# Splitting the streamed gate and up expert weight loads into two half-tile DMAs with earlier slot release

A Trainium2 kernel in raw Bass, reviewed for correctness before it was run.

## The reference

~~~python
import math
import jax, jax.numpy as jnp
from jax import lax
import numpy as np
D_MODEL = 1024
BATCH = 1
SEQ = 512
DEPTH = 1
HEAD_DIM = 64
DIL_GROUPS = ((128, 1), (512, 4), (2048, 16))
HEADS_PER_GROUP = 4
N_HEADS_A = HEADS_PER_GROUP * len(DIL_GROUPS)
MAX_WINDOW = 2048
N_HEADS_B = 8
QBLOCK = 128
REL_BUCKETS = 32
REL_MAX_DIST = 2048
N_EXPERTS = 64
TOP_K = 8
D_EXPERT = 256
D_SHARED = 256
ROUTE_SCALE = 2.5
TOKEN_BLOCK = 128
EPS = 1e-6
WIDTH_A = 3 * N_HEADS_A * HEAD_DIM
WIDTH_B = 3 * N_HEADS_B * HEAD_DIM
D_IN = WIDTH_A + WIDTH_B + N_HEADS_B
OUT_A = HEADS_PER_GROUP * HEAD_DIM
OUT_B = N_HEADS_B * HEAD_DIM
kernel_name = "hybrid_dilated_fox_moe_block"
def rmsnorm(x, g):
    xf = x.astype(jnp.float32)
    y = xf * lax.rsqrt(jnp.mean(xf * xf, axis=-1, keepdims=True) + EPS)
    return (y * g.astype(jnp.float32)).astype(x.dtype)
def rel_bucket(dist):
    max_exact = REL_BUCKETS // 2
    n = jnp.maximum(dist.astype(jnp.float32), 1.0)
    large = max_exact + (jnp.log(n / max_exact) / math.log(REL_MAX_DIST / max_exact)
                         * (REL_BUCKETS - max_exact)).astype(jnp.int32)
    large = jnp.minimum(large, REL_BUCKETS - 1)
    return jnp.where(dist < max_exact, dist, large)
def swiglu(x, w_g, w_u, w_d):
    return (jax.nn.silu(x @ w_g) * (x @ w_u)) @ w_d
def dilated_attention(q, k, v, rel_bias):
    b, _, s, dh = q.shape
    pad = ((0, 0), (0, 0), (MAX_WINDOW, 0), (0, 0))
    k_pad = jnp.pad(k, pad)
    v_pad = jnp.pad(v, pad)
    groups = []
    for g, (w, d) in enumerate(DIL_GROUPS):
        hs = slice(g * HEADS_PER_GROUP, (g + 1) * HEADS_PER_GROUP)
        offs = d * jnp.arange(w // d + 1, dtype=jnp.int32)
        bias = rel_bias[rel_bucket(offs)][:, hs].T.astype(jnp.float32)
        groups.append((q[:, hs], k_pad[:, hs], v_pad[:, hs], offs, bias))
    def block(n):
        t = n * QBLOCK + jnp.arange(QBLOCK, dtype=jnp.int32)
        outs, lses = [], []
        for qg, kg_all, vg_all, offs, bias in groups:
            q_blk = lax.dynamic_slice_in_dim(qg, n * QBLOCK, QBLOCK, axis=2)
            pos = t[:, None] - offs[None, :]
            idx = pos + MAX_WINDOW
            kg = kg_all[:, :, idx]
            vg = vg_all[:, :, idx]
            sc = jnp.einsum('bhqd,bhqjd->bhqj', q_blk, kg).astype(jnp.float32)
            sc = sc + bias[None, :, None, :]
            sc = jnp.where((pos >= 0)[None, None], sc, -jnp.inf)
            lse = jax.nn.logsumexp(sc, axis=-1)
            p = jnp.exp(sc - lse[..., None])
            outs.append(jnp.einsum('bhqj,bhqjd->bhqd', p.astype(vg.dtype), vg))
            lses.append(lse)
        wgt = jax.nn.softmax(jnp.stack(lses, 0), axis=0)
        o = jnp.sum(jnp.stack(outs, 0).astype(jnp.float32) * wgt[..., None], axis=0)
        return o.astype(q.dtype)
    o = lax.map(block, jnp.arange(s // QBLOCK))
    return o.transpose(1, 0, 3, 2, 4).reshape(b, s, OUT_A)
def forgetting_attention(q, k, v, cum_logf):
    b, _, s, dh = q.shape
    kpos = jnp.arange(s, dtype=jnp.int32)
    def block(n):
        t = n * QBLOCK + jnp.arange(QBLOCK, dtype=jnp.int32)
        q_blk = lax.dynamic_slice_in_dim(q, n * QBLOCK, QBLOCK, axis=2)
        c_q = lax.dynamic_slice_in_dim(cum_logf, n * QBLOCK, QBLOCK, axis=2)
        sc = jnp.einsum('bhqd,bhkd->bhqk', q_blk, k).astype(jnp.float32)
        sc = sc + c_q[..., None] - cum_logf[:, :, None, :]
        sc = jnp.where((t[:, None] >= kpos[None, :])[None, None], sc, -jnp.inf)
        p = jax.nn.softmax(sc, axis=-1)
        return jnp.einsum('bhqk,bhkd->bhqd', p.astype(v.dtype), v)
    o = lax.map(block, jnp.arange(s // QBLOCK))
    return o.transpose(1, 0, 3, 2, 4).reshape(b, s, OUT_B)
def moe_ffn(h, w_router, router_bias, w_gate_e, w_up_e, w_down_e, w_gate_s, w_up_s, w_down_s):
    n, d = h.shape
    scores = jax.nn.sigmoid(h.astype(jnp.float32) @ w_router.astype(jnp.float32))
    _, top_idx = lax.top_k(scores + router_bias.astype(jnp.float32), TOP_K)
    top_s = jnp.take_along_axis(scores, top_idx, axis=-1)
    top_w = top_s / jnp.sum(top_s, axis=-1, keepdims=True) * ROUTE_SCALE
    gates = jnp.sum(jax.nn.one_hot(top_idx, N_EXPERTS, dtype=jnp.float32) * top_w[..., None], axis=1)
    gates = gates.astype(h.dtype)
    def block(args):
        xb, gb = args
        hg = jnp.einsum('td,edf->tef', xb, w_gate_e)
        hu = jnp.einsum('td,edf->tef', xb, w_up_e)
        hmid = jax.nn.silu(hg) * hu * gb[..., None]
        return jnp.einsum('tef,efd->td', hmid, w_down_e)
    nb = n // TOKEN_BLOCK
    routed = lax.map(block, (h.reshape(nb, TOKEN_BLOCK, d), gates.reshape(nb, TOKEN_BLOCK, N_EXPERTS)))
    return routed.reshape(n, d) + swiglu(h, w_gate_s, w_up_s, w_down_s)
def setup_inputs(seed: int = 0) -> dict:
    key = jax.random.key(seed)
    ks = jax.random.split(key, 24)
    nrm = lambda k, shape, scale: jax.random.normal(k, shape, jnp.float32) * scale
    D = D_MODEL
    return {
        "x": nrm(ks[0], (BATCH, SEQ, D), 1.0),
        "g_mix": 1.0 + nrm(ks[1], (D,), 0.02),
        "w_in": nrm(ks[2], (D, D_IN), D ** -0.5),
        "q_norm_a": 1.0 + nrm(ks[3], (HEAD_DIM,), 0.02),
        "k_norm_a": 1.0 + nrm(ks[4], (HEAD_DIM,), 0.02),
        "q_norm_b": 1.0 + nrm(ks[5], (HEAD_DIM,), 0.02),
        "k_norm_b": 1.0 + nrm(ks[6], (HEAD_DIM,), 0.02),
        "rel_bias": nrm(ks[7], (REL_BUCKETS, N_HEADS_A), 0.5),
        "b_forget": 3.0 + nrm(ks[8], (N_HEADS_B,), 0.5),
        "w_gate": nrm(ks[9], (D, 2 * D), D ** -0.5),
        "b_gate": nrm(ks[10], (2 * D,), 0.02),
        "w_proj_a": nrm(ks[11], (OUT_A, D), OUT_A ** -0.5),
        "w_proj_b": nrm(ks[12], (OUT_B, D), OUT_B ** -0.5),
        "w_out": nrm(ks[13], (D, D), D ** -0.5),
        "g_ffn": 1.0 + nrm(ks[14], (D,), 0.02),
        "w_router": nrm(ks[15], (D, N_EXPERTS), D ** -0.5),
        "router_bias": nrm(ks[16], (N_EXPERTS,), 0.01),
        "w_gate_e": nrm(ks[17], (N_EXPERTS, D, D_EXPERT), D ** -0.5),
        "w_up_e": nrm(ks[18], (N_EXPERTS, D, D_EXPERT), D ** -0.5),
        "w_down_e": nrm(ks[19], (N_EXPERTS, D_EXPERT, D), D_EXPERT ** -0.5),
        "w_gate_s": nrm(ks[20], (D, D_SHARED), D ** -0.5),
        "w_up_s": nrm(ks[21], (D, D_SHARED), D ** -0.5),
        "w_down_s": nrm(ks[22], (D_SHARED, D), D_SHARED ** -0.5),
    }
def reference(x, g_mix, w_in, q_norm_a, k_norm_a, q_norm_b, k_norm_b, rel_bias, b_forget,
              w_gate, b_gate, w_proj_a, w_proj_b, w_out, g_ffn, w_router, router_bias,
              w_gate_e, w_up_e, w_down_e, w_gate_s, w_up_s, w_down_s):
    b, s, d = x.shape
    scale = HEAD_DIM ** -0.5
    for _ in range(DEPTH):
        h = rmsnorm(x, g_mix)
        proj = h @ w_in
        pa = proj[..., :WIDTH_A].reshape(b, s, 3, N_HEADS_A, HEAD_DIM)
        pb = proj[..., WIDTH_A:WIDTH_A + WIDTH_B].reshape(b, s, 3, N_HEADS_B, HEAD_DIM)
        f_logit = proj[..., WIDTH_A + WIDTH_B:]
        qa = (rmsnorm(pa[:, :, 0], q_norm_a) * scale).transpose(0, 2, 1, 3)
        ka = rmsnorm(pa[:, :, 1], k_norm_a).transpose(0, 2, 1, 3)
        va = pa[:, :, 2].transpose(0, 2, 1, 3)
        y_a = dilated_attention(qa, ka, va, rel_bias)
        qb = (rmsnorm(pb[:, :, 0], q_norm_b) * scale).transpose(0, 2, 1, 3)
        kb = rmsnorm(pb[:, :, 1], k_norm_b).transpose(0, 2, 1, 3)
        vb = pb[:, :, 2].transpose(0, 2, 1, 3)
        log_f = jax.nn.log_sigmoid(f_logit.astype(jnp.float32) + b_forget.astype(jnp.float32))
        cum_logf = jnp.cumsum(log_f, axis=1).transpose(0, 2, 1)
        y_b = forgetting_attention(qb, kb, vb, cum_logf)
        gates = jax.nn.sigmoid(h @ w_gate + b_gate)
        merged = gates[..., :d] * (y_a @ w_proj_a) + gates[..., d:] * (y_b @ w_proj_b)
        x = x + merged @ w_out
        h2 = rmsnorm(x, g_ffn).reshape(b * s, d)
        ffn = moe_ffn(h2, w_router, router_bias, w_gate_e, w_up_e, w_down_e,
                      w_gate_s, w_up_s, w_down_s)
        x = x + ffn.reshape(b, s, d)
    return x
_drawn_inputs = setup_inputs
def setup_inputs(seed=0):
    import zlib
    import numpy as np
    out = dict(_drawn_inputs(seed))
    spreads = {}
    factors = {'q_norm_a': 3.041,
     'k_norm_a': 3.919,
     'b_gate': 5.398,
     'q_norm_b': 2.934,
     'k_norm_b': 2.737}
    for name, (base, spread) in spreads.items():
        noise = np.random.default_rng([zlib.crc32(name.encode()), seed]).standard_normal(out[name].shape)
        drawn = base * np.exp(spread * noise) if base else spread * noise
        out[name] = __import__('jax').numpy.asarray(drawn.astype(out[name].dtype))
    for name, factor in factors.items():
        out[name] = (out[name] * factor).astype(out[name].dtype)
    return out
~~~

## The kernel before

This version passed the check below.

Parts that the change does not touch are left out, as marked.

~~~python
import math
from contextlib import ExitStack
import numpy as np
import concourse.bass as bass
from concourse import mybir
P = 128
HEAD_DIM = 64
DIL_GROUPS = ((128, 1), (512, 4), (2048, 16))
HEADS_PER_GROUP = 4
REL_BUCKETS, REL_MAX_DIST = 32, 2048
TOP_K = 8
ROUTE_SCALE = 2.5
EPS = 1e-6
MASKED = -1e30
NEVER = -3e38
SLOTS = 96
DMA_ENGINES = 16
QUAD = 4
WARM_UP = 56
NO_TOKEN = 1024
SEQ = 512
DIST = SEQ + P
def layer(nc, x, g_mix, w_in, q_norm_a, k_norm_a, q_norm_b, k_norm_b, rel_bias, b_forget, w_gate, b_gate,
          w_proj_a, w_proj_b, w_out, g_ffn, w_router, router_bias, w_gate_e, w_up_e, w_down_e,
          w_gate_s, w_up_s, w_down_s, consts, bias_table, out):
    f32, bf16, i32, u32 = mybir.dt.float32, mybir.dt.bfloat16, mybir.dt.int32, mybir.dt.uint32
    ALU, ACT, AX = mybir.AluOpType, mybir.ActivationFunctionType, mybir.AxisListType
    E, D, F = w_gate_e.shape
    N = x.shape[1]
    x_rows, out_rows = x[0], out[0]
    NT, ND, NF = N // P, D // P, F // P
    HG = HEADS_PER_GROUP
    NG = len(DIL_GROUPS)
    HA, HB = HG * NG, b_forget.shape[0]
    WA, WB = HA * HEAD_DIM, HB * HEAD_DIM
    COLS = 512
    HALF = ND // 2
    RING = ND + HALF
    ROUNDS = -(-N // SLOTS)
    SH = NT
    ITEMS = SH + E
    hn_dram = nc.dram_tensor("hn_dram", [N, D], f32, kind="Internal").ap()
    vec_dram = nc.dram_tensor("vec_dram", [HA, DIST], f32, kind="Internal")
    negc_dram = nc.dram_tensor("negc_dram", [HB, N], f32, kind="Internal").ap()
    share_dram = nc.dram_tensor("share_dram", [HG, NG, N], f32, kind="Internal")
    in_chunks = [("qk", 0, COLS), ("qk", COLS, COLS), ("qk", 2 * COLS, COLS), ("va", 2 * WA, HG * HEAD_DIM),
                 ("va", 2 * WA + HG * HEAD_DIM, COLS), ("qb", 3 * WA, WB), ("kb", 3 * WA + WB, WB), ("vb", 3 * WA + 2 * WB, WB)]
    NIN = len(in_chunks)
    NCHUNK = NIN + 2 * D // COLS
    A_UNITS, B_UNITS, G_UNITS = 5 * NT, NIN * NT, NIN * NT + 2 * D // P
    O_UNITS = G_UNITS + D // COLS * NT
    unit_kind = lambda n: in_chunks[n // NT][0] if n < B_UNITS else "gate"
    makes_qk = lambda n: 0 <= n < B_UNITS and unit_kind(n) in ("qk", "qb", "kb")
    WITH_FORGET, BY_RESIDUE = 3, 4
    UA, UB = HG // 2 * NT, HB // 2 * NT
# ... lines 56 to 97 left out
    with ctx:
        def sb(name, shape, dt=f32):
            return ctx.enter_context(nc.sbuf_tensor(name, shape, dt))
        def sem(name):
            return ctx.enter_context(nc.semaphore(name))
# ... lines 103 to 125 left out
        KB = 256
        with ExitStack() as view_ctx:
            wpb_low, gu_more, _, xT_parts, _, gu_parts = (view_ctx.enter_context(nc.sbuf_tensor(name, [P, kb * KB], dt)) for name, kb, dt in (
# ... lines 129 to 132 left out
        with ExitStack() as split_ctx:
            hT_hi, hT_lo, w_hi = (split_ctx.enter_context(nc.sbuf_tensor(name, [P, blocks, N], mybir.dt.float32r))
                                  for name, blocks in (("hT_hi", ND), ("hT_lo", ND), ("w_hi", RING)))
        arena_x = sb("arena_x", [P, 56 * KB])
        def at(kb, cols):
# ... lines 138 to 168 left out
        WP_AHEAD = 4
        ring_hi, ring_lo = (t[:, 0:HALF, :].rearrange("p b c -> p (b c)") for t in (w_hi, w_lo))
        wp_hi = [r[:, i * 6 * P:(i + 1) * 6 * P].rearrange("p (j c) -> p j c", j=6) for r in (ring_hi, ring_lo) for i in range(2)]
        yT_hi = [r[:, 12 * P:16 * P] for r in (ring_hi, ring_lo)] + [gu_parts[:, (8 + 2 * j) * KB:(10 + 2 * j) * KB] for j in range(4)]
# ... lines 173 to 182 left out
        h2T = at(96, ND * N).rearrange("p (j t) -> p j t", j=ND)
        wgu = [at(k, 2 * ND * F).rearrange("p (g j c) -> p g j c", g=2, j=ND) for k in (40, 121, 153, 0)]
        wd = [at(k, NF * D).rearrange("p (j c) -> p j c", j=NF) for k in (56, 137, 169, 64)]
        y = [at(24 + 4 * i, D) for i in range(2)]
# ... lines 187 to 193 left out
        CHUNKS = 4
        PER = ND // CHUNKS
# ... lines 196 to 207 left out
        bank = [ctx.enter_context(nc.psum_tensor(f"bank{i}", [P, 512], f32)) for i in range(8)]
# ... lines 209 to 244 left out
        logits_psum, scores_sig, mask_ready, counts_psum, routed = (
            sem(n) for n in ("logits_psum", "scores_sig", "mask_ready", "counts_psum", "routed"))
        w_in_sem = [[sem(f"w_slot{n}_{k}") for k in "gud"] for n in range(4)]
        onehot_ready, idx_psum, idx_ready, idx_kept = sem("onehot_ready"), sem("idx_psum"), sem("idx_ready"), sem("idx_kept")
        gathered = [sem(f"gathered{i}") for i in range(4)]
        gffn_in, gu_hi_ready, gu_lo_ready, gu_part, xT_hi_ready, xT_split = (
            sem(n) for n in ("gffn_in", "gu_hi_ready", "gu_lo_ready", "gu_part", "xT_hi_ready", "xT_split"))
        xT_psum, gu_psum, silu_ready = sem("xT_psum"), sem("gu_psum"), sem("silu_ready")
        mid_ready, midT_psum, midT_hi, midT_ready = sem("mid_ready"), sem("midT_psum"), sem("midT_hi"), sem("midT_ready")
# ... lines 254 to 263 left out
        def turned_rows(c):
            return psT[c][:].rearrange("p (j s) -> p j s", j=HALF)
        def these_rows(k):
            return (lambda t: t) if isinstance(k, int) and k == 0 else held
# ... lines 268 to 278 left out
        def raw_of(c, j):
            return raw[j // HALF + (2 if c >= NCHUNK else 0)][:, j % HALF, 0:chunk_cols(c)]
        def split_of(t, c, j):
            return t[:, (ND * c + j + (HALF if c >= NCHUNK else 0)) % RING, 0:chunk_cols(c)]
        def in_token_order(g, by_token, by_tile):
            by_tile = by_tile.rearrange("p (r m) -> p r m", r=NT)[:, :, ::-1]
            return by_token.rearrange("p (m r) -> p r m" if g else "p (r m) -> p r m", r=NT), by_tile
        def to_split(n):
            c, t = n // NT + 1, n % NT
            if c == NCHUNK or c >= NCHUNK + D // COLS:
                return []
            return [(c, j) for j in ({0: (0, 1), 1: (2, 3), NT - 1: range(HALF, ND)}.get(t, ()))]
        def columns_of(m):
            return slice(m * P, (m + 1) * P)
        def yT_of(k):
            return yTa[k] if k < 2 else yTb[:, k - 2, :]
        block = ctx.enter_context(nc.Block())
        @block.sync
        def _(sp):
            def load_x(t):
                sp.dma_start(xin[t], x_rows[t * P:(t + 1) * P, :]).then_inc(x_in[t], 16)
            def load_half(c, i):
                cols = in_chunks[c][2] if c < NIN else COLS
                if c < NIN:
                    src = w_in[:, in_chunks[c][1]:in_chunks[c][1] + cols].rearrange("(p j) c -> p j c", p=P)
                elif c < NCHUNK:
                    src = w_gate[:, (c - NIN) * COLS:(c - NIN + 1) * COLS].rearrange("(p j) c -> p j c", p=P)
                else:
                    src = w_out[:, (c - NCHUNK) * COLS:(c - NCHUNK + 1) * COLS].rearrange("(j p) c -> p j c", p=P)
                if c != NCHUNK:
                    after(sp, split_lo, ND * (c - 1) + HALF * (i + 1) if c else 0)
                sp.dma_start(raw[i + (2 if c >= NCHUNK else 0)][:, :, 0:cols], src[:, i * HALF:(i + 1) * HALF, :]).then_inc(chunk_in[i], 16)
                if c == WITH_FORGET:
                    c0 = 3 * WA + 3 * WB
                    src = w_in[:, c0:c0 + HB].rearrange("(p j) c -> p j c", p=P)
                    sp.dma_start(raw[i][:, :, cols:cols + HB], src[:, i * HALF:(i + 1) * HALF, :]).then_inc(chunk_in[i], 16)
            def load_chunk(c):
                for i in range(2):
# ... lines 317 to 326 left out
            sp.dma_start(bforget[:], b_forget.rearrange("(h o) -> h o", o=1)).then_inc(forget_in, 16)
            for c, g in enumerate((q_norm_a, k_norm_a, q_norm_b, k_norm_b)):
                for half in range(2):
                    sp.dma_start(gains[half * HEAD_DIM:(half + 1) * HEAD_DIM, c:c + 1], g.rearrange("(d o) -> d o", o=1)).then_inc(gains_in, 16)
            load_chunk(1)
            sp.dma_start(bgateT[:], b_gate).then_inc(small_in, 16)
# ... lines 333 to 341 left out
            for g in range(NG):
                c0, c1, d0 = ((0, 2 * P, N - 2 * P), (2 * P, 3 * P, 0), (3 * P, 4 * P, 0))[g]
                sp.dma_start(bias_a[:, :, c0:c1], bass.AP(vec_dram, g * HG * DIST + d0, [[1, P], [DIST, HG], [1, c1 - c0]])).then_inc(bias_in, 16)
            for c in range(4, NIN):
                load_chunk(c)
# ... lines 347 to 359 left out
            for w in range(2):
                for h in range(2):
                    src = bass.AP(share_dram, (2 * w + h) * NG * N, [[0, HEAD_DIM], [N, NG], [1, N]])
                    sp.dma_start(share_b[h * HEAD_DIM:(h + 1) * HEAD_DIM, w], src).then_inc(share_in[w], 16)
            load_half(NCHUNK - 1, 1)
            sp.wait_ge(combined, 2)
            for j in range(2):
                sp.dma_start(wpa[j], w_proj_a[j * P:(j + 1) * P, :]).then_inc(proj_in, 16)
            sp.wait_ge(split_lo, ND * NCHUNK)
            for j in range(4):
                sp.dma_start(wpb[j], w_proj_b[j * P:(j + 1) * P, :]).then_inc(proj_in, 16)
            sp.wait_ge(scores_added, UA + UB)
            load_chunk(NCHUNK)
            sp.wait_ge(pv_psum, UA + UB)
            for t in (2,):
                sp.dma_start(x1[t], x_rows[t * P:(t + 1) * P, :]).then_inc(x1_in[t], 16)
            sp.wait_ge(proj_psum, ND)
            for t in (0, 1, 3):
                sp.dma_start(x1[t], x_rows[t * P:(t + 1) * P, :]).then_inc(x1_in[t], 16)
            load_chunk(NCHUNK + 1)
            sp.wait_ge(added, ND)
            sp.dma_start(gffn_row, g_ffn.rearrange("(o d) -> o d", o=1).broadcast_to([P, D])).then_inc(gffn_in, 16)
            def load_w(n, k, e):
                t = (w_gate_e, w_up_e, w_down_e)[k]
                src = t[bass.ds(e, 1)].rearrange("o (p j) f -> p (o j) f", p=P)
                dst = (wgu[n][:, 0], wgu[n][:, 1], wd[n])[k]
                sp.dma_start(dst, src).then_inc(w_in_sem[n][k], 16)
            sp.wait_ge(merged_ready, ND)
            sp.dma_start(wgu[3][:, 0], w_gate_s.rearrange("(p j) f -> p j f", p=P)).then_inc(shared_in, 16)
            sp.dma_start(wgu[3][:, 1], w_up_s.rearrange("(p j) f -> p j f", p=P)).then_inc(shared_in, 16)
            sp.dma_start(wd[3], w_down_s.rearrange("(p j) f -> p j f", p=P)).then_inc(shared_in, 16)
            sp.dma_start(wr, w_router.rearrange("(p j) e -> p j e", p=P)).then_inc(router_in, 16)
            for k in range(3):
                load_w(0, k, 0)
            for t in range(NT):
                sp.wait_ge(hn_ready, t + 1)
                sp.dma_start(hn_dram[t * P:(t + 1) * P, :], hn[:, t, :]).then_inc(hn_stored, 16)
            sp.wait_ge(dense_ready, O_UNITS)
            for n in (1, 2):
                for k in range(3):
                    load_w(n, k, n)
            sp.wait_ge(wd_ready, 2)
            load_w(3, 2, 3)
            def store_base(t):
                sp.wait_ge(y_ready, 2 * (t + 1))
                sp.dma_start(out_rows[t * P:(t + 1) * P, :], y[t % 2]).then_inc(based[t % 2], 16)
            for t in range(SH - 2):
                store_base(t)
            sp.wait_ge(gu_psum, SH)
            for k in range(2):
                load_w(3, k, 3)
            for t in range(SH - 2, SH):
                store_base(t)
            regs = [sp.alloc_register(f"turn_value{i}") for i in range(2)]
            with sp.Fori(1, E // 4) as m:
                for n in range(4):
                    k = 4 * m + n
                    for reg, v in zip(regs, (CHUNKS * (k - 3), 2 * (k - 2))):
                        sp.reg_mov(reg, v)
                    read_gu, read_d = (bass.RuntimeValue.of_register_unchecked(r, min_val=1, max_val=2 * 16 * E) for r in regs)
                    sp.wait_ge(gu_lo_ready, read_gu)
                    load_w(n, 0, k)
                    load_w(n, 1, k)
                    sp.wait_ge(wd_ready, read_d)
                    load_w(n, 2, k)
            more = sp.value_load(rounds_i[0:1, 0:1], min_val=0, max_val=ROUNDS - 1)
            with sp.If(more > 0):
                with sp.Fori(0, more * E) as it:
                    sp.wait_ge(o_free, it + 1)
                    for k in range(3):
                        load_w(0, k, it % E)
            with sp.Else():
                pass
        @block.gpsimd
        def _(pool):
            nc.gpsimd.memset(minus_half[:], -0.5).then_inc(pool_set, 1)
            pool.wait_ge(pool_set, 1)
            def root(dst, src, n, width):
                pool.wait_ge(mean_ready, n)
                nc.gpsimd.tensor_tensor(dst, src, minus_half[:, 0:width], ALU.pow).then_inc(rnorm_ready, 1)
            n = 0
            for t in range(NT):
                n += 1
                root(hn_r[:, t:t + 1], hn_ms[:, t:t + 1], n, 1)
            for q in range(B_UNITS):
                if makes_qk(q):
                    n += 1
                    root(rnorm[:, q % 2, :], mean[:, q % 2, :], n, HB)
            for t in range(NT):
                n += 1
                root(hn_r[:, t:t + 1], hn_ms[:, t:t + 1], n, 1)
            pool.wait_ge(hn_stored, 16 * NT)
            for b in range(2):
                pool.wait_ge(tr_ready[b], uses[b])
            for i in range(4):
                nc.gpsimd.memset(xg[i], 0.0).then_inc(pool_set, 1)
            pool.wait_ge(pool_set, 5)
            last_row = pool.to_reg(N - 1)
            def take_turn(before):
                after(pool, turns, before)
                nc.gpsimd.tensor_tensor(turn[:], minus_half[0:16, 0:1], minus_half[0:16, 0:1], ALU.add).then_inc(turns, 1)
            def gather(slot, before, done):
                take_turn(before)
                pool.indirect_dma_start(out=xg[slot], out_offset=None, in_=hn_dram,
                                        in_offset=bass.IndirectOffsetOnAxis(idxg[slot][:, 0:1], 0),
                                        bounds_check=last_row, oob_is_err=False).then_inc(done, 16)
            def scatter(slot, idx, before, done):
                take_turn(before)
                pool.indirect_dma_start(out=out_rows, out_offset=bass.IndirectOffsetOnAxis(idx[:, 0:1], 0),
                                        in_=y[slot], in_offset=None, bounds_check=last_row, oob_is_err=False,
                                        compute_op=ALU.add).then_inc(done, 16)
            def gather_k(k, slot, before):
                after(pool, xT_psum, k - 3)
# ... lines 473 to 491 left out
            for k in range((E - 5) // 4 * 4, E - 5):
                pair(k, k % 4)
            more = pool.value_load(rounds_i[0:1, 0:1], min_val=0, max_val=ROUNDS - 1)
            for k in range(E - 5, E):
                scatter_k(k, k % 4, 5 + 2 * (E - 5) + k - (E - 5))
# ... lines 497 to 507 left out
        def _(act):
# ... lines 509 to 521 left out
            def split_block(c, j):
                act.wait_ge(chunk_in[j // HALF], chunk_landed(c))
                if c == NCHUNK:
                    act.wait_ge(dense_ready, G_UNITS)
                elif j < HALF:
                    after(act, dense_ready, NT * (c - 1))
                else:
                    after(act, half_used, c)
                nc.scalar.activation(split_of(w_hi, c, j), raw_of(c, j), ACT.Copy).then_inc(split_hi, 1)
            def copy_vec(g):
                step = NT if g else 1
                for h in range(2):
                    act.wait_ge(vec_psum, 2 * g + h + 1)
                    half = DIST // 2
                    c0 = h * half // step
                    found = psS[h][0:HG, step - 1:(half if h == 0 or g == 0 else N - half):step]
                    nc.scalar.activation(vec[:, g * DIST + c0:g * DIST + c0 + found.shape[1]], found, ACT.Copy).then_inc(vec_free, 1)
            def high_hT(t):
                for b in range(2):
                    act.wait_ge(tr_used[b], order[("x", t, b)][1] + 1)
                cols = slice(t * P, (t + 1) * P)
                nc.scalar.activation(hT_hi[:, :, cols], hT[:, :, cols], ACT.Copy).then_inc(hT_hi_ready, 1)
            square_x(0)
# ... lines 545 to 555 left out
            def copy_qk(n):
# ... lines 557 to 559 left out
                kind = unit_kind(n)
                cols = slice(t * P, (t + 1) * P)
                src = psT[b][:].rearrange("p (h q) -> p h q", q=P)
                if kind == "qk":
                    for i in range(2):
                        pair = 4 * (n // NT) + 2 * i
                        key, g = divmod(pair // 2, NG)
                        dst, part = (qTa, kTa)[key][:, 2 * g:2 * g + 2, :], src[:, 2 * i:2 * i + 2, :]
                        if g:
                            m = P // NT
# ... lines 570 to 577 left out
                else:
                    gain, dst = (2, qTb) if kind == "qb" else (3, kTb)
                    last = nc.scalar.activation(dst[:, :, cols], src, ACT.Copy, scale=gains[:, gain:gain + 1])
                last.then_inc(tr_used[b], 1)
            def dense(n):
# ... lines 583 to 613 left out
            def exp_a(u):
                act.wait_ge(scores_ready, u + 1)
                i, c0 = tile_a(u), first_col_a(u)
                for s in range(2):
                    h = 2 * (u // NT) + s
                    for g, (a, z) in enumerate(((c0, 2 * P), (2 * P, 3 * P), (3 * P, 4 * P))):
                        last = nc.scalar.activation(sc_a[u % 2][:, s, a:z], sc_a[u % 2][:, s, a:z], ACT.Exp, bias=negmax_a[:, g, i, h:h + 1],
                                                    accum_out=rowsum_a[:, g, i, h:h + 1])
# ... lines 622 to 629 left out
            def turned_stat(k, dst):
                b, c = order[("st", k)]
                act.wait_ge(tr_ready[b], c + 1)
                dst, src = in_token_order(k % NG, dst, psT[b][0:HG, :])
                nc.scalar.activation(dst, src, ACT.Copy).then_inc(tr_used[b], 1)
            sq_count = [0]
            act.wait_ge(squared, NT)
# ... lines 637 to 705 left out
            SIG_AHEAD = 3
# ... lines 707 to 724 left out
            def split_wd(slot, h, high=wd_hi):
                cols = slice(h * 512, (h + 1) * 512)
                return nc.scalar.activation(high[:, :, cols], wd[slot][:, :, cols], ACT.Copy)
            act.wait_ge(shared_in, 48)
# ... lines 729 to 753 left out
            def wd_i(it, slot):
                act.wait_ge(w_in_sem[slot][2], lands(it - SH, 16, slot))
                for h in range(2):
                    act.wait_ge(y_psum, 2 * it - 1 + h)
                    split_wd(slot, h).then_inc(wd_hi_ready, 1)
            def gu_hi_k(k, slot, c):
                for g in range(2):
                    act.wait_ge(w_in_sem[slot][g], lands(k, 16, slot))
                if c < CHUNKS - 1:
                    after(act, gu_part, (CHUNKS - 1) * (k - 1) + c + 1)
                else:
                    act.wait_ge(gu_psum, SH + k)
                nc.scalar.activation(gu_hi[c].rearrange("p g j c -> p g (j c)"),
                                     wgu[slot][:, :, PER * c:PER * (c + 1), :].rearrange("p g j c -> p g (j c)"), ACT.Copy).then_inc(gu_hi_ready, 1)
            def xT_hi_k(k):
                act.wait_ge(xT_psum, k + 1)
# ... lines 770 to 772 left out
                for c in range(2):
                    nc.scalar.activation(these_rows(k)(xT_hi[:, c * HALF:(c + 1) * HALF, :]), these_rows(k)(turned_rows(c)), ACT.Copy).then_inc(xT_hi_ready, 1)
            def keep_idx(k, u):
                act.wait_ge(idx_ready, k + 1)
                after(act, scattered, 16 * (k - 3))
                nc.scalar.activation(idxs[u][:], idxg[u][:], ACT.Copy).then_inc(idx_kept, 1)
            def step(it, n, slot, more=True):
                k = it - SH
                keep_idx(k, slot)
                if more:
                    for c in range(CHUNKS - 1):
                        gu_hi_k(k + 1, (slot + 1) % 4, c)
                silu_i(it, n)
                if not more:
                    act.wait_ge(w_in_sem[slot][2], lands(k, 16, slot))
                    for h in range(2):
                        split_wd(slot, h, last_hi).then_inc(wd_hi_ready, 1)
# ... lines 790 to 792 left out
                if more:
                    xT_hi_k(k + 1)
                    gu_hi_k(k + 1, (slot + 1) % 4, CHUNKS - 1)
                y_i(it - 1, 1 - n)
                midT_i(it, n, SLOTS)
                wd_i(it, slot)
            for it in range(SH):
# ... lines 800 to 804 left out
                if it == SH - 1:
                    xT_hi_k(0)
                    gu_hi_k(0, 0, CHUNKS - 1)
                midT_i(it, it % 2, P)
                if it == SH - 2:
                    act.wait_ge(hn_ready, NT)
                    act.wait_ge(onehot_ready, 1)
                    act.wait_ge(logits_psum, 1)
                    for c in range(CHUNKS - 1):
                        gu_hi_k(0, 0, c)
            keep_idx(0, 0)
            for c in range(CHUNKS - 1):
                gu_hi_k(1, 1, c)
            silu_i(SH, 0)
            xT_hi_k(1)
            gu_hi_k(1, 1, CHUNKS - 1)
            midT_i(SH, 0, SLOTS)
            wd_i(SH, 0)
# ... lines 823 to 831 left out
            y_i(ITEMS - 1, 1)
            more = act.value_load(rounds_i[0:1, 0:1], min_val=0, max_val=ROUNDS - 1)
            with act.If(more > 0):
                with act.Fori(0, more * E) as it:
                    act.wait_ge(o_gu, it + 1)
                    silu_of(0).then_inc(o_silu, 1)
                    act.wait_ge(w_in_sem[0][2], 4 * E + 16 * it + 16)
                    split_wd(0, 0)
                    split_wd(0, 1).then_inc(o_wd_hi, 1)
# ... lines 841 to 848 left out
        def _(dve):
# ... lines 850 to 854 left out
            means = [0]
            def mean_of(dst, src, count):
                means[0] += 1
                nc.vector.tensor_scalar(dst, src, 1.0 / count, EPS, ALU.mult, ALU.add).then_inc(mean_ready, 1)
                dve.wait_ge(rnorm_ready, means[0])
            for g in range(1, NG):
# ... lines 861 to 878 left out
            def low_hT(t):
                cols = slice(t * P, (t + 1) * P)
                dve.wait_ge(hT_hi_ready, t + 1)
                nc.vector.tensor_tensor(hT_lo[:, :, cols], hT[:, :, cols], hT_hi[:, :, cols].bitcast(f32), ALU.subtract).then_inc(hT_lo_ready, 1)
# ... lines 883 to 979 left out
            def share_step(v):
                if v == 1:
                    (dst, src), used = turned_stat(0)
                    nc.vector.tensor_copy(dst, src).then_inc(used, 1)
                if v == 2:
                    (dst, src), used = turned_stat(2)
                    nc.vector.tensor_copy(dst, src).then_inc(used, 1)
                    dve.wait_ge(used, order[("st", 2)][1] + 1)
                    b, c = order[("st", 1)]
# ... lines 989 to 1016 left out
            def add_b(v):
# ... lines 1018 to 1020 left out
                w = width_b(v)
                for s, h in enumerate(heads_b(v)):
                    last = nc.vector.scalar_tensor_tensor(sc_b[v % 2][:, s * w:(s + 1) * w], psS[s][:, 0:w], cq[:, tile_b(v), h:h + 1], negc[:, h, 0:w],
                                                          ALU.add, ALU.add)
# ... lines 1025 to 1123 left out
            for n in range(G_UNITS, O_UNITS):
# ... lines 1125 to 1128 left out
                dve.wait_ge(x1_in[t], 16)
                cols = slice(h * COLS, (h + 1) * COLS)
                nc.vector.tensor_tensor(x1[t][:, cols], psD[n % 2][:], x1[t][:, cols], ALU.add).then_inc(x1_ready, 1)
                if h == 1:
# ... lines 1133 to 1142 left out
            def make_onehot(n, e):
                col = pos[:, :, bass.ds(e, 1)]
                to = held(onehot[n])
                return nc.vector.tensor_tensor(to, held(iota_b[:].unsqueeze(1)).broadcast_to(to.shape), col.unsqueeze(3).broadcast_to(to.shape), ALU.is_equal)
# ... lines 1147 to 1149 left out
            def copy_xT_all():
                for c in range(2):
                    last = nc.vector.tensor_copy(xT_all[:, c * HALF:(c + 1) * HALF, :], turned_rows(c))
                return last
            def times_up(n, rows_, g):
# ... lines 1155 to 1161 left out
            def xT_k(k):
                dve.wait_ge(xT_psum, k + 1)
                dve.wait_ge(gu_psum, SH + k)
                for c in range(2):
                    dve.wait_ge(xT_hi_ready, 2 * k + c + 1)
                    half = slice(c * HALF, (c + 1) * HALF)
                    nc.vector.tensor_tensor(these_rows(k)(xT_lo[:, half, :]), these_rows(k)(turned_rows(c)), these_rows(k)(xT_hi[:, half, :].bitcast(f32)), ALU.subtract).then_inc(xT_split, 1)
            def gu_lo_k(k, slot, c):
                dve.wait_ge(gu_hi_ready, CHUNKS * k + c + 1)
                flat = lambda t: t.rearrange("p g j c -> p g (j c)")
                raw_part = wgu[slot][:, :, PER * c:PER * (c + 1), :]
                nc.vector.tensor_tensor(flat(gu_lo[c]), flat(raw_part), flat(gu_hi[c]).bitcast(f32), ALU.subtract).then_inc(gu_lo_ready, 1)
            def low_midT(n, rows_):
                these = held if rows_ == SLOTS else (lambda t: t)
                src = psM[:, 0:NF * P].rearrange("p (j s) -> p j s", j=NF)
                return nc.vector.tensor_tensor(these(midT[n][1]), these(src), these(midT[n][0].bitcast(f32)), ALU.subtract)
            def low_wd(slot, h, high=wd_hi, low=wd_lo):
                cols = slice(h * 512, (h + 1) * 512)
                return nc.vector.tensor_tensor(low[:, :, cols], wd[slot][:, :, cols], high[:, :, cols].bitcast(f32), ALU.subtract)
            def low_midT_i(it, n, rows_):
# ... lines 1182 to 1241 left out
            xT_k(0)
            for c in range(CHUNKS - 1):
                gu_lo_k(0, 0, c)
            y_shared(2)
            low_midT_i(3, 1, P)
            dve.wait_ge(y_ready, 6)
            gu_lo_k(0, 0, CHUNKS - 1)
            idx_k(3, 3)
            onehot_k(4, 0)
            def expert(k, u, ix=True, oh=True, xt=True):
                if xt:
                    for c in range(CHUNKS - 1):
                        gu_lo_k(k + 1, (u + 1) % 4, c)
                dve.wait_ge(idx_ready, k + 1)
                mid_i(SH + k, u % 2, P, gate[:, u:u + 1])
                if xt:
                    xT_k(k + 1)
                    gu_lo_k(k + 1, (u + 1) % 4, CHUNKS - 1)
                if not xt:
                    dve.wait_ge(wd_hi_ready, 2 * k + 3)
# ... lines 1262 to 1279 left out
            for k in range(E - 8, E):
                expert(k, k % 4, ix=k + 4 < E, oh=k + 5 < E, xt=k + 1 < E)
            more = dve.value_load(rounds_i[0:1, 0:1], min_val=0, max_val=ROUNDS - 1)
            with dve.If(more > 0):
                with dve.Fori(0, more) as r:
# ... lines 1285 to 1304 left out
        def _(pe):
            def transposes(key, parts):
                b, c = order[key]
                after(pe, tr_used[b], c)
                for n, (src, k) in enumerate(parts):
                    last = nc.tensor.transpose(psT[b][0:src.shape[1], n * P:n * P + k], src, ident[0:k, 0:k])
                last.then_inc(tr_ready[b], 1)
            def keep_warm(count):
# ... lines 1313 to 1332 left out
            def dense_step(n, j):
# ... lines 1334 to 1347 left out
                w = [split_of(x, c, j) for x in (w_hi, w_lo)]
                for k, (a, b) in enumerate(((0, 0), (0, 1), (1, 0))):
                    if B_UNITS <= n < G_UNITS:
                        left, right = w[a][:, t * P:(t + 1) * P], (hT_hi, hT_lo)[b][:, j, :]
                    else:
                        left, right = stationary_of((hT_hi, hT_lo)[a], j, t, c == BY_RESIDUE), w[b]
                    last = nc.tensor.matmul(psD[n % 2][:, 0:chunk_cols(c)], left, right, start=(j == 0 and k == 0), stop=(j == ND - 1 and k == 2))
                if t == NT - 1 and j == HALF - 1:
                    last.then_inc(half_used, 1)
                if j == ND - 1:
# ... lines 1358 to 1368 left out
            def scores_a(u):
                i, w = tile_a(u), u // NT
                after(pe, scores_ready, u)
                for g in range(NG):
                    c0, k0 = (first_col_a(u), max(i - 1, 0) * P) if g == 0 else ((1 + g) * P, i * P)
                    c1 = (2 + g) * P
                    for s in range(2):
                        rows = slice(s * HEAD_DIM, (s + 1) * HEAD_DIM)
                        last = nc.tensor.matmul(psS[s][:, c0:c1], qTa[rows, 2 * g + w, i * P:(i + 1) * P], kTa[rows, 2 * g + w, k0:k0 + c1 - c0],
                                                start=True, stop=True)
# ... lines 1379 to 1383 left out
            def weighted_a(u):
# ... lines 1385 to 1388 left out
                found = blocks_a(u)
                for n, (g, b) in enumerate(found):
                    for s in range(2):
                        head = g * HG + 2 * (u // NT) + s
# ... lines 1393 to 1395 left out
            def scores_b(v):
                i, w = tile_b(v), width_b(v)
                after(pe, scores_ready, UA + v)
                for c0 in range(0, w, 2 * P):
                    c1 = min(c0 + 2 * P, w)
                    for s, h in enumerate(heads_b(v)):
                        rows = slice(s * HEAD_DIM, (s + 1) * HEAD_DIM)
                        nc.tensor.matmul(psS[s][:, c0:c1], qTb[rows, h // 2, i * P:(i + 1) * P], kTb[rows, h // 2, c0:c1], start=True, stop=(c1 < w))
                for s in range(2):
                    last = nc.tensor.matmul(psS[s][:, i * P:(i + 1) * P], ident_b[:], mask_b[:], start=False, stop=True)
                last.then_inc(scores_psum, 1)
            def weighted_b(v):
# ... lines 1408 to 1412 left out
                for b in range(tile_b(v) + 1):
                    for s, h in enumerate(heads_b(v)):
                        last = nc.tensor.matmul(psV[s * HEAD_DIM:(s + 1) * HEAD_DIM, 0:P], vb[:, b, h * HEAD_DIM:(h + 1) * HEAD_DIM], pT_b[:, s, b, :],
                                                start=(b == 0), stop=(b == tile_b(v)))
# ... lines 1417 to 1472 left out
            for m in range(ND):
                after(pe, added, m - 1)
                pe.wait_ge(wp_ready, m + 1)
                for k in range(6):
# ... lines 1477 to 1480 left out
                    to = psD[m % 2] if k < 2 else psS[m % 2]
                    for i, (left, right) in enumerate(((high, yT_hi[k]), (high, yT_low[k]), (low, yT_hi[k]))):
                        last = nc.tensor.matmul(to[:], left, right, start=(k in (0, 2) and i == 0), stop=(k in (1, 5) and i == 2))
                last.then_inc(proj_psum, 1)
# ... lines 1485 to 1492 left out
            def gate_up(n, rows, lhs, slot):
                for j in range(ND):
                    last = nc.tensor.matmul(psG[n][0:rows, :].rearrange("s (g c) -> s g c", g=2), lhs[:, j, 0:rows], wgu[slot][:, :, j, :], start=(j == 0), stop=(j == ND - 1))
                return last
            def gate_up_split(k, n):
                out_ = psG[n][:].rearrange("s (g c) -> s g c", g=2)
                for c in range(CHUNKS):
                    pe.wait_ge(gu_lo_ready, CHUNKS * k + c + 1)
                    for j in range(PER):
                        if j == 0 and c % 2 == 0:
                            pe.wait_ge(xT_split, 2 * k + c // 2 + 1)
                        for i, (a, b) in enumerate(((xT_hi, gu_hi), (xT_hi, gu_lo), (xT_lo, gu_hi))):
                            last = nc.tensor.matmul(out_, a[:, PER * c + j, :], b[c][:, :, j, :], start=(c == 0 and j == 0 and i == 0),
                                                    stop=(c == CHUNKS - 1 and j == PER - 1 and i == 2))
                    if c < CHUNKS - 1:
                        last.then_inc(gu_part, 1)
                return last
# ... lines 1510 to 1513 left out
            def down(n, h, rows, w=(wd_hi, wd_lo)):
                for j in range(NF):
                    for k, (a, b) in enumerate(((0, 0), (0, 1), (1, 0))):
                        last = nc.tensor.matmul(psY[h][0:rows, :], midT[n][a][:, j, 0:rows], w[b][:, j, h * 512:(h + 1) * 512],
                                                start=(j == 0 and k == 0), stop=(j == NF - 1 and k == 2))
                return last
            def find_slots(n, e):
                for t in range(NT):
                    last = nc.tensor.matmul(psI[:, 0:6], onehot[n][:, t, :], table[:, t, bass.ds(e, 1), :].rearrange("p a b -> p (a b)"),
                                            start=(t == 0), stop=(t == NT - 1))
                return last
            def transpose_rows(slot):
                for j in range(ND):
                    c = j % HALF * P
                    last = nc.tensor.transpose(psT[j // HALF][:, c:c + P], xg[slot][:, j::ND], ident)
                return last
            def is_shared(it):
# ... lines 1531 to 1600 left out
            down_i(ITEMS - 1, 1)
            more = pe.value_load(rounds_i[0:1, 0:1], min_val=0, max_val=ROUNDS - 1)
            with pe.If(more > 0):
                pe.wait_ge(scattered, 16 * E)
                with pe.Fori(0, more * E) as it:
# ... lines 1606 to 1611 left out
                    for k in range(2):
                        pe.wait_ge(w_in_sem[0][k], 4 * E + 16 * it + 16)
                    gate_up(0, P, xT_all, 0).then_inc(o_gu, 1)
                    pe.wait_ge(o_mid, it + 1)
# ... lines 1616 to 1623 left out
_INS = ["x", "g_mix", "w_in", "q_norm_a", "k_norm_a", "q_norm_b", "k_norm_b", "rel_bias", "b_forget", "w_gate", "b_gate",
        "w_proj_a", "w_proj_b", "w_out", "g_ffn", "w_router", "router_bias", "w_gate_e", "w_up_e", "w_down_e",
        "w_gate_s", "w_up_s", "w_down_s"]
def shape_constants():
# ... lines 1628 to 1646 left out
    table = np.zeros((REL_BUCKETS + 1, len(DIL_GROUPS), DIST), np.float32)
    for g, (window, step) in enumerate(DIL_GROUPS):
        seen = (dist >= 0) & (dist <= window) & (dist % step == 0)
        for b in range(REL_BUCKETS):
# ... lines 1651 to 1653 left out
def kernel(**inputs):
# ... lines 1655 to 1662 left out
    args = [nc.dram_tensor(f"in_{name}", a.shape, mb.dt.from_np(a.dtype), kind="ExternalInput").ap() for name, a in given.items()]
    out = nc.dram_tensor("out_0", given["x"].shape, mb.dt.float32, kind="ExternalOutput").ap()
# ... lines 1665 to 1668 left out
~~~

## The change

The steady-state expert loop on the sync queue refills a gate/up weight slot only after all four chunks of the slot's previous expert have been split into high and low parts. The change refills each slot in two halves. The first four row blocks of gate and up are loaded once chunks 0 and 1 of expert k-4 have been consumed, and the other four once chunks 2 and 3 have been. The aim is that weight traffic starts half an expert earlier and the DMA queues stay busier.

~~~diff
--- before.py
+++ after.py
@@ -409,18 +409,24 @@
             for k in range(2):
                 load_w(3, k, 3)
             for t in range(SH - 2, SH):
                 store_base(t)
-            regs = [sp.alloc_register(f"turn_value{i}") for i in range(2)]
+            def load_half_w(n, half, e):
+                blocks = slice(half * HALF, (half + 1) * HALF)
+                for k, t in enumerate((w_gate_e, w_up_e)):
+                    src = t[bass.ds(e, 1)].rearrange("o (p j) f -> p (o j) f", p=P)
+                    sp.dma_start(wgu[n][:, k, blocks, :], src[:, blocks, :]).then_inc(w_in_sem[n][k], 16)
+            regs = [sp.alloc_register(f"turn_value{i}") for i in range(3)]
             with sp.Fori(1, E // 4) as m:
                 for n in range(4):
                     k = 4 * m + n
-                    for reg, v in zip(regs, (CHUNKS * (k - 3), 2 * (k - 2))):
+                    for reg, v in zip(regs, (CHUNKS * (k - 4) + CHUNKS // 2, CHUNKS * (k - 3), 2 * (k - 2))):
                         sp.reg_mov(reg, v)
-                    read_gu, read_d = (bass.RuntimeValue.of_register_unchecked(r, min_val=1, max_val=2 * 16 * E) for r in regs)
+                    read_half, read_gu, read_d = (bass.RuntimeValue.of_register_unchecked(r, min_val=1, max_val=2 * 16 * E) for r in regs)
+                    sp.wait_ge(gu_lo_ready, read_half)
+                    load_half_w(n, 0, k)
                     sp.wait_ge(gu_lo_ready, read_gu)
-                    load_w(n, 0, k)
-                    load_w(n, 1, k)
+                    load_half_w(n, 1, k)
                     sp.wait_ge(wd_ready, read_d)
                     load_w(n, 2, k)
             more = sp.value_load(rounds_i[0:1, 0:1], min_val=0, max_val=ROUNDS - 1)
             with sp.If(more > 0):
~~~

## The check

The check is the build for the chip, then a run in the instruction-level simulator with its race detector on. The run must end, and the outputs must be finite and agree with the reference within bounds. The ways it can end:

A. it passes
B. a data race: two accesses to the same memory (SBUF, PSUM or DRAM) that nothing orders, a PSUM bank conflict among them
C. a semaphore race: a wait that different increments can meet, or an increment or clear that is not ordered with a wait and can change what the wait sees
D. deadlock or hang: instructions wait on each other for ever, whether the build finds the cycle, the simulator stops, or the run times out
E. NaN or inf turns up in an output or on the way
F. wrong values: finite, but they differ from the reference by more than the check allows
G. a read of memory that was never written or still holds another tile's data, or an access out of bounds
H. the build refuses the kernel: no space, an operand or instruction that the hardware rules do not allow, or a check of the builder such as low-precision accumulation
I. the chip stops the program with an error

## The review, before the run

**Slot reuse (write after read), safe.** `PER` is 8/4 = 2, so half 0 (blocks 0–3) is exactly chunks 0 and 1.
- `CHUNKS * (k - 4) + CHUNKS // 2` is 2 for k=4, which means `gu_lo_k(0, 0, 0)` and `gu_lo_k(0, 0, 1)` are done.
- VectorE increments `gu_lo_ready` in order. Each `gu_lo_k` waits on `gu_hi_ready`, so ScalarE's read of the same raw blocks is finished too.
- Half 1 keeps the old bound, `CHUNKS * (k - 3)`.

**Sync-queue progress, safe.** The waits for one k are 4(k-4)+2, then 4(k-3), then `wd_ready` at 2(k-2). The new wait is weaker than the one after it, so it adds no cycle. The smallest value is 2, within `min_val=1`.

**Shapes, safe.** `wgu[n][:, k, blocks, :]` and `src[:, blocks, :]` are both [128, 4, 256] f32. The inner `k` in `load_half_w` is the gate/up index and does not disturb the outer `k`. One more register is small.

**Semaphore counts, not safe.** `load_half_w` adds 16 to `w_in_sem[n][0]` and 16 to `w_in_sem[n][1]` on each call, and it is called twice per expert. Each looped expert now adds 32 to each semaphore where it added 16. The preloaded experts 0–3 still use `load_w` and add 16.

The consumers are unchanged: `act.wait_ge(w_in_sem[slot][g], lands(k, 16, slot))` in `gu_hi_k`. The body of `lands` is not shown. The overflow wait `4 * E + 16 * it + 16` shows the convention: 256 on slot 0 after 16 experts, or 16 per expert. So expert 4 waits for 32, expert 8 for 48 and expert 12 for 64.

Slot 0, gate semaphore:

| Event | Value |
|---|---|
| expert 0 landed | 16 |
| expert 4, one half landed | 32 |
| expert 4, both halves landed | 48 |
| expert 8, both halves landed | 80 |
| end of loop (16 + 15·32) | 496 |

For expert 4, `wait_ge(..., 32)` passes when one half has landed. SP issues half 1 without waiting for half 0 to complete; the only wait between them is on `gu_lo_ready`. Both DMAs can be in flight on one semaphore. The missing 16 can come from half 0, from half 1, or from a mix of their per-engine increments. The Trainium skill's page "DMA: Bandwidth & Descriptors" warns of exactly this: completions on one queue are not first-in first-out, and two in-flight DMAs sharing a semaphore can fill a count early.

After that wait, ScalarE's `gu_hi_k(4, 0, 2)` and `gu_hi_k(4, 0, 3)` read blocks 4–7 with nothing ordering them after half 1. For expert 8 the wait of 48 is already met by expert 4's loads, so all four chunks may read old or partly overwritten weights. VectorE's `gu_lo_k` inherits the same ordering through `gu_hi_ready`. The overflow waits are equally early: 272 against a counter already at 496.

**Down weights, safe.** `load_w(n, 2, k)` still adds 16 once per expert, so `wd_i`'s use of `lands` remains right.

**PSUM and numerics.** No PSUM access, bank or matmul flag changes.

**Which report comes first.** The ambiguous wait precedes the read it fails to protect. At expert 4 the wait for 32 can be met by either of two unordered increments of 16, so a detector that tracks semaphore increments should stop there. If it treats same-queue DMAs as ordered, the first report is instead the data race on `wgu[0]`, between half 1's write and ScalarE's read. Without a detector, wrong values would follow.

**Least trusted place:** the two `.then_inc(w_in_sem[n][k], 16)` per expert in `load_half_w`, against `lands(k, 16, slot)`.

A 2%, B 35%, C 56%, D 1%, E 1%, F 3%, G 1%, H 1%, I 0%

Forecast: C.

## The result

The version failed with a semaphore race.

~~~text
SemaphoreRace: Activation (I-1696) waits for semaphore $190 w_slot0_g >= 32, which can be met by SP (I-231) (incremented it to 32) and also by SP (I-238) (incremented it to 48): on hardware the wait may pass after either.
~~~

## The repair

A later version passed the same check. Against the failing version:

~~~diff
--- before.py
+++ after.py
@@ -378,49 +378,51 @@
                 sp.dma_start(x1[t], x_rows[t * P:(t + 1) * P, :]).then_inc(x1_in[t], 16)
             load_chunk(NCHUNK + 1)
             sp.wait_ge(added, ND)
             sp.dma_start(gffn_row, g_ffn.rearrange("(o d) -> o d", o=1).broadcast_to([P, D])).then_inc(gffn_in, 16)
             def load_w(n, k, e):
                 t = (w_gate_e, w_up_e, w_down_e)[k]
                 src = t[bass.ds(e, 1)].rearrange("o (p j) f -> p (o j) f", p=P)
                 dst = (wgu[n][:, 0], wgu[n][:, 1], wd[n])[k]
                 sp.dma_start(dst, src).then_inc(w_in_sem[n][k], 16)
+            def load_half_w(n, half, e):
+                blocks = slice(half * HALF, (half + 1) * HALF)
+                for g, t in enumerate((w_gate_e, w_up_e)):
+                    src = t[bass.ds(e, 1)].rearrange("o (p j) f -> p (o j) f", p=P)
+                    sp.dma_start(wgu[n][:, g, blocks, :], src[:, blocks, :]).then_inc(w_in_sem[n][half], 16)
             sp.wait_ge(merged_ready, ND)
             sp.dma_start(wgu[3][:, 0], w_gate_s.rearrange("(p j) f -> p j f", p=P)).then_inc(shared_in, 16)
             sp.dma_start(wgu[3][:, 1], w_up_s.rearrange("(p j) f -> p j f", p=P)).then_inc(shared_in, 16)
             sp.dma_start(wd[3], w_down_s.rearrange("(p j) f -> p j f", p=P)).then_inc(shared_in, 16)
             sp.dma_start(wr, w_router.rearrange("(p j) e -> p j e", p=P)).then_inc(router_in, 16)
-            for k in range(3):
-                load_w(0, k, 0)
+            for half in range(2):
+                load_half_w(0, half, 0)
+            load_w(0, 2, 0)
             for t in range(NT):
                 sp.wait_ge(hn_ready, t + 1)
                 sp.dma_start(hn_dram[t * P:(t + 1) * P, :], hn[:, t, :]).then_inc(hn_stored, 16)
             sp.wait_ge(dense_ready, O_UNITS)
             for n in (1, 2):
-                for k in range(3):
-                    load_w(n, k, n)
+                for half in range(2):
+                    load_half_w(n, half, n)
+                load_w(n, 2, n)
             sp.wait_ge(wd_ready, 2)
             load_w(3, 2, 3)
             def store_base(t):
                 sp.wait_ge(y_ready, 2 * (t + 1))
                 sp.dma_start(out_rows[t * P:(t + 1) * P, :], y[t % 2]).then_inc(based[t % 2], 16)
             for t in range(SH - 2):
                 store_base(t)
             sp.wait_ge(gu_psum, SH)
-            for k in range(2):
-                load_w(3, k, 3)
+            for half in range(2):
+                load_half_w(3, half, 3)
             for t in range(SH - 2, SH):
                 store_base(t)
-            def load_half_w(n, half, e):
-                blocks = slice(half * HALF, (half + 1) * HALF)
-                for k, t in enumerate((w_gate_e, w_up_e)):
-                    src = t[bass.ds(e, 1)].rearrange("o (p j) f -> p (o j) f", p=P)
-                    sp.dma_start(wgu[n][:, k, blocks, :], src[:, blocks, :]).then_inc(w_in_sem[n][k], 16)
             regs = [sp.alloc_register(f"turn_value{i}") for i in range(3)]
             with sp.Fori(1, E // 4) as m:
                 for n in range(4):
                     k = 4 * m + n
                     for reg, v in zip(regs, (CHUNKS * (k - 4) + CHUNKS // 2, CHUNKS * (k - 3), 2 * (k - 2))):
                         sp.reg_mov(reg, v)
                     read_half, read_gu, read_d = (bass.RuntimeValue.of_register_unchecked(r, min_val=1, max_val=2 * 16 * E) for r in regs)
                     sp.wait_ge(gu_lo_ready, read_half)
                     load_half_w(n, 0, k)
@@ -757,20 +759,19 @@
                 act.wait_ge(midT_psum, it + 1)
                 after(act, y_psum, 2 * (it - 1))
                 copy_midT(n, rows).then_inc(midT_hi, 1)
             def wd_i(it, slot):
                 act.wait_ge(w_in_sem[slot][2], lands(it - SH, 16, slot))
                 for h in range(2):
                     act.wait_ge(y_psum, 2 * it - 1 + h)
                     split_wd(slot, h).then_inc(wd_hi_ready, 1)
             def gu_hi_k(k, slot, c):
-                for g in range(2):
-                    act.wait_ge(w_in_sem[slot][g], lands(k, 16, slot))
+                act.wait_ge(w_in_sem[slot][c * 2 // CHUNKS], lands(k, 32, slot))
                 if c < CHUNKS - 1:
                     after(act, gu_part, (CHUNKS - 1) * (k - 1) + c + 1)
                 else:
                     act.wait_ge(gu_psum, SH + k)
                 nc.scalar.activation(gu_hi[c].rearrange("p g j c -> p g (j c)"),
                                      wgu[slot][:, :, PER * c:PER * (c + 1), :].rearrange("p g j c -> p g (j c)"), ACT.Copy).then_inc(gu_hi_ready, 1)
             def xT_hi_k(k):
                 act.wait_ge(xT_psum, k + 1)
                 act.wait_ge(gu_psum, SH + k)
@@ -1610,19 +1611,19 @@
                 pe.wait_ge(scattered, 16 * E)
                 with pe.Fori(0, more * E) as it:
                     nc.tensor.matmul(psM[0:1, 0:1], ident_b[:, 0:1], ident_b[:, 0:1], start=True, stop=True).then_inc(o_free, 1)
                     pe.wait_ge(o_onehot, it + 1)
                     find_slots(0, it % E).then_inc(o_idx_psum, 1)
                     pe.wait_ge(o_gathered, 16 * it + 16)
                     transpose_rows(0).then_inc(o_xT_psum, 1)
                     pe.wait_ge(o_xT, it + 1)
                     for k in range(2):
-                        pe.wait_ge(w_in_sem[0][k], 4 * E + 16 * it + 16)
+                        pe.wait_ge(w_in_sem[0][k], 8 * E + 16 * it + 16)
                     gate_up(0, P, xT_all, 0).then_inc(o_gu, 1)
                     pe.wait_ge(o_mid, it + 1)
                     transpose_mid(0, P).then_inc(o_midT_psum, 1)
                     pe.wait_ge(o_midT, it + 1)
                     pe.wait_ge(o_wd, it + 1)
                     down(0, 0, P)
                     down(0, 1, P).then_inc(o_y_psum, 1)
                     pe.wait_ge(o_y, it + 1)
             with pe.Else():
~~~

## Which parts matter

Each of these was run through the same check:

- the repair without its part at lines 1619 to 1619 (from `pe.wait_ge(w_in_sem[0][k], 4 * E + 16 * it + 16)`) of the failing version: passed the check
- only the part of the repair at lines 766 to 767 (from `for g in range(2):`) of the failing version: deadlocked ("DeadlockException: Deadlock detected! / simulate(): machine quiescent with 8 timeline(s) still parked — deadlock: /   core 0 I-1560: parked on SemWait { wait: SyncWait { sync_type: semaphore, id: 190, ant_name: Some("w_slot0_g"), wait_mode: sem_ge_imm, wait_value: Some(32), wait_reg: None }, receive_overhead_ns: 8 }")
- the repair without its part at lines 392 to 393 (from `for k in range(3):`) of the failing version: deadlocked ("DeadlockException: Deadlock detected! / simulate(): machine quiescent with 8 timeline(s) still parked — deadlock: /   core 0 I-1566: parked on SemWait { wait: SyncWait { sync_type: semaphore, id: 190, ant_name: Some("w_slot0_g"), wait_mode: sem_ge_imm, wait_value: Some(32), wait_reg: None }, receive_overhead_ns: 8 }")
- the repair without its part at lines 399 to 400 (from `for k in range(3):`) of the failing version: deadlocked ("DeadlockException: Deadlock detected! / simulate(): machine quiescent with 8 timeline(s) still parked — deadlock: /   core 0 I-1586: parked on SemWait { wait: SyncWait { sync_type: semaphore, id: 193, ant_name: Some("w_slot1_g"), wait_mode: sem_ge_imm, wait_value: Some(32), wait_reg: None }, receive_overhead_ns: 4 }")
- the repair without its part at lines 409 to 417 (from `for k in range(2):`) of the failing version: deadlocked ("DeadlockException: Deadlock detected! / simulate(): machine quiescent with 8 timeline(s) still parked — deadlock: /   core 0 I-1652: parked on SemWait { wait: SyncWait { sync_type: semaphore, id: 199, ant_name: Some("w_slot3_g"), wait_mode: sem_ge_imm, wait_value: Some(32), wait_reg: None }, receive_overhead_ns: 4 }")
- only the part of the repair at lines 387 to 387 (from `sp.wait_ge(merged_ready, ND)`) of the failing version: failed with a semaphore race, as before

## Why

**The cause.** `load_half_w` signals by matrix: `.then_inc(w_in_sem[n][k], 16)`, with `k` the gate/up index. It is called twice per expert, so each looped expert adds 32 to its slot's gate semaphore and 32 to its up semaphore. The preloads still add 16, and `gu_hi_k` still waits for `lands(k, 16, slot)`.

Count `w_slot0_g` (`w_in_sem[0][0]`):
- `load_w(0, 0, 0)` takes it to 16.
- On the first loop trip, with k=4, `load_half_w(0, 0, k)` and `load_half_w(0, 1, k)` take it to 32 and 48.

These are the only increments that can reach 32 and 48, so SP I-231 and I-238 are the two gate halves of expert 4. The body of `lands` is left out, but the message's 32 fits 16 per expert in the slot, which makes the wait belong to `gu_hi_k(4, 0, c)`. Which chunk it is stays open.

SP puts only `sp.wait_ge(gu_lo_ready, read_gu)` between the halves, and that wait says nothing about the first half's completion. Both may be in flight, and either can supply the missing 16. By the same count the wait of 48 for expert 8 is met by expert 4's loads.

**What removes it.** Three things must agree:
- The redefined `load_half_w` signals `w_in_sem[n][half]`, so each semaphore counts one half, gate and up together.
- The preloads of slots 0 to 3 also go through it, so every expert adds 32 per half.
- `act.wait_ge(w_in_sem[slot][c * 2 // CHUNKS], lands(k, 32, slot))` makes chunks 0 and 1 wait for all of half 0, and chunks 2 and 3 for all of half 1.

This is a cure. A wait for the full 32 cannot pass until both DMAs of that half have landed. The next increment cannot come early either: expert 8's half 0 needs `gu_lo_ready` at 18, which follows expert 4's waits for chunks 0 and 1. Its half 1 needs 20, which follows the waits for chunks 2 and 3.

**What the part runs show.** The new wait alone deadlocks.
- The waiter is ScalarE in `gu_hi_k(0, 0, c)`, in the shared-expert loop, asking for 32.
- `load_w(0, k, 0)` gave only 16. SP's next increment of that semaphore is later in its stream, inside `sp.Fori(1, E // 4)`, behind `gu_lo_ready >= 2`.
- VectorE raises that count only after `gu_hi_ready`, which the parked ScalarE must raise.

Leaving the slot 0 preload unchanged gives the same wait. Leaving slots 1 and 2, or slot 3, unchanged gives it on `w_slot1_g` or `w_slot3_g`. Each preload part is therefore needed.

The new definition alone leaves the race, because the old `def load_half_w` further down rebinds the name before any call. The run without lines 409 to 417 keeps that old definition as well as the old slot 3 preload. By count the stuck wait on `w_slot3_g` comes from that preload's 16; what the old definition alone would do was not run.

**Not needed for the check.** The repair passes without the overflow change to `8 * E`. The arithmetic still supports it: slot 0 ends at 16 × 32 = 512 = `8 * E`, so the old `4 * E + 16 * it + 16` would be met early. That branch runs only if `more > 0`. Nothing printed shows whether the check enters it, though a skipped branch would explain the pass.

The early-release wait `read_half` and the third register are unchanged by the repair and are not at fault.

## On a chip

It could do harm on a chip: ScalarE could split gate or up blocks that have not landed, giving wrong weights with no error. This rests on the counts in the code and on the Trainium skill's page "DMA: Bandwidth & Descriptors", which says DMAs on one queue need not complete in order and reports stale reads on trn2 when two in flight shared a semaphore. No chip run is shown.

## The review in hindsight

The review named both the cause and the letter. The deciding step was the table for slot 0's gate semaphore: 16 from expert 0, then 32 and 48 from the two halves of expert 4, set against an unchanged wait of 32. The 32, the 48 and the wait of 32 are the numbers in the tool's message. It also saw that no wait on SP covers the first half's completion, and it chose the semaphore race over the data race because the ambiguous wait comes before the reads.

One real gap is in the consequence. After saying the missing 16 could come from either half, it listed only `gu_hi_k(4, 0, 2)` and `gu_hi_k(4, 0, 3)` as unprotected for expert 4. If a mix of the two halves' per-engine increments supplies the count, chunks 0 and 1 are exposed as well. That is why a larger wait for the later chunks alone would not do: with both halves in flight on one semaphore, chunks 0 and 1 need either the full count or, as in the repair, a semaphore for their half.

## What to carry to other kernels

When one DMA is split into several, recount every increment of its semaphore against every wait, preloads and rarely taken branches included. Two DMAs in flight on one semaphore cannot be told apart by an intermediate value: wait for the full total, or give each separately consumed piece its own semaphore, and either way check that no later load can add to that semaphore before the wait has passed or the later load's issuer has waited for the counted ones. Change all producers of that semaphore together with the waits, because raising the wait while a preload still adds the old amount deadlocked here. A part that passes when removed may not have been exercised, so check its arithmetic by hand.
